# A change to a kernel

A Trainium2 kernel in Tile. Each change is traced through the code before it is run; then its result is given, and at the end why.

## The inputs

From the reference program:

~~~python
D_MODEL = 1024
BATCH = 1
SEQ = 512
DEPTH = 1
HEAD_DIM = 64
N_DIFF_HEADS = 4
DIFF_V_DIM = 2 * HEAD_DIM
N_SB_HEADS = 8
DIFF_QK_WIDTH = N_DIFF_HEADS * 2 * HEAD_DIM
DIFF_V_WIDTH = N_DIFF_HEADS * DIFF_V_DIM
SB_WIDTH = N_SB_HEADS * HEAD_DIM
MIX_WIDTH = DIFF_V_WIDTH + SB_WIDTH
QKV_WIDTH = 2 * DIFF_QK_WIDTH + DIFF_V_WIDTH + 3 * SB_WIDTH
QKV_SPLITS = (DIFF_QK_WIDTH, 2 * DIFF_QK_WIDTH, 2 * DIFF_QK_WIDTH + DIFF_V_WIDTH,
              2 * DIFF_QK_WIDTH + DIFF_V_WIDTH + SB_WIDTH,
              2 * DIFF_QK_WIDTH + DIFF_V_WIDTH + 2 * SB_WIDTH)
D_FF = 2816
CONV_WIDTH = 3
N_BUCKETS = 32
MAX_DISTANCE = 128
Q_BLOCK = 128
RMS_EPS = 1e-6
MIX_WIDTH_2 = D_MODEL
NSA_HEADS = MIX_WIDTH_2 // 2 // HEAD_DIM
NSA_KV_HEADS = 2
SWA_HEADS = MIX_WIDTH_2 // 2 // HEAD_DIM
SWA_KV_HEADS = 2
CMP_BLOCK = 32
CMP_STRIDE = 16
CMP_HIDDEN = 256
SEL_BLOCK = 64
SEL_TOPK = 16
SEL_Q_CHUNK = 64
NSA_WINDOW = 512
SWA_WINDOW = 128
BAND_BLOCK = 128
N_NSA_BRANCHES = 3
def setup_inputs(seed=0):
    out = dict(first_inputs(seed))
    for name, value in second_inputs(seed + 1).items():
        if name != "x":
            out[name + "_2"] = value
    return out
def setup_inputs(seed=0):
    import zlib
    import numpy as np
    out = dict(_drawn_inputs(seed))
    spreads = {}
    factors = {'lambda_q1': 3.721,
     'lambda_k1': 2.7,
     'lambda_q2': 64.0,
     'conv_b': 6.533,
     'cmp_k_pos_2': 27.021,
     'cmp_k_b1_2': 64.0,
     'cmp_v_b1_2': 21.551,
     'swa_sinks_2': 6.992}
    for name, (base, spread) in spreads.items():
        noise = np.random.default_rng([zlib.crc32(name.encode()), seed]).standard_normal(out[name].shape)
        drawn = base * np.exp(spread * noise) if base else spread * noise
        out[name] = jnp.asarray(drawn.astype(out[name].dtype))
    for name, factor in factors.items():
        out[name] = (out[name] * factor).astype(out[name].dtype)
    return out
~~~

## The kernel

This version passes the check below. Parts that the changes do not touch are left out, as marked.

~~~python
import math
from contextlib import ExitStack
import concourse.bass as bass
import concourse.tile as tile
from concourse import mybir
F32 = mybir.dt.float32
F32R = mybir.dt.float32r
AF = mybir.ActivationFunctionType
ALU = mybir.AluOpType
AX = mybir.AxisListType
PSUM = bass.MemoryType.PSUM
P = 128
T = 512
D = 1024
NT = T // P
KD = D // P
FF = 2816
KF = FF // P
EPS = 1e-6
NEG = -1e30
LAM_INIT = 0.8 - 0.6
N_BUCKETS = 32
C_CAUSAL = 0
C_DIST = P
C_BAND = C_DIST + 512
C_CMP = C_BAND + 256
C_CMASK = C_CMP + 4 * 32
C_SLOPE = C_CMASK + 32
C_END = C_SLOPE + 8
E_COLS = 640
def f32(ap):
    return ap.bitcast(F32)
def bcast_rows(ap, n):
    return bass.AP(tensor=ap.tensor, offset=ap.offset, ap=[[0, P], [1, n]])
class Core:
    def __init__(self, tc, stack):
        self.tc, self.nc = tc, tc.nc
        pool = lambda name, bufs=1, **kw: stack.enter_context(tc.tile_pool(name=name, bufs=bufs, **kw))
        self.const = pool("const")
        self.wp = pool("weights")
        self.HT = pool("hidden").tile([P, 2, 2, KD, 256], F32R, name="HT")
        self.np = pool("norm")
# ... lines 43 to 48 left out
    def share(self, **uses):
        self.uses = {u: list(b) for u, b in uses.items()}
    def turn(self, use):
        i = self.uses[use].pop(0)
        self.uses[use].append(i)
        return i
    def bank(self, use, shape=None, dtype=F32):
        if isinstance(use, str):
            i = self.turn(use)
        else:
            i, use = use, "n"
        return self.ps.tile(shape or [P, 512], dtype, tag=f"bank{i}", bufs=1, name="ps_" + use)
    def fetch(self, src, r0, nk, cols):
        n = sum(c[1] for c in cols)
        st = self.wp.tile([P, nk, n], F32, tag="stage", bufs=2, name="stage")
        v = src.rearrange("(k p) n -> p k n", p=P)
        at = 0
        for c0, m in cols:
            self.nc.sync.dma_start(st[:, :, at:at + m], v[:, r0:r0 + nk, c0:c0 + m])
            at += m
        return st
    def split(self, src, ft=None, lo_on=None):
        shape = list(src.shape)
        if ft:
            hi, lo = (ft.tile(shape, F32R, tag="ft", bufs=self.nft, name=x) for x in ("xhi", "xlo"))
        else:
            hi = self.wp.tile(shape, F32R, tag="whi", bufs=3, name="whi")
            lo = self.wp.tile(shape, F32R, tag="wlo", bufs=3, name="wlo")
        self.nc.scalar.copy(hi, src)
        (lo_on or self.lo_on).tensor_sub(lo, src, f32(hi))
        return hi, lo
    def halves(self, src, n, pool):
        hi = pool.tile([P, 512], F32R, tag="hl", bufs=self.nhl, name="th")
        lo = pool.tile([P, 512], F32R, tag="hl", bufs=self.nhl, name="tl")
        self.nc.scalar.copy(hi[:, :n], src)
        self.nc.vector.tensor_sub(lo[:, :n], src, f32(hi[:, :n]))
        return hi, lo
    def mm3(self, out, a, b, first, last, **kw):
        mm = self.nc.tensor.matmul
        mm(out, a[0], b[0], start=first, stop=False, **kw)
        mm(out, a[0], b[1], start=False, stop=False, **kw)
        mm(out, a[1], b[0], start=False, stop=last, **kw)
    def align(self):
        self.np.tile([P, 8], F32, name="fill")
    def small(self, shape, name):
        return self.np.tile(shape, F32, tag="small" + name, bufs=3, name=name)
    def rstd(self, ss, n, width, times=None):
        nc = self.nc
        ms = self.small([P, n], f"ms{n}")
        if times is None:
            nc.vector.tensor_scalar(ms, ss, 1.0 / width, EPS, op0=ALU.mult, op1=ALU.add)
        else:
            nc.vector.scalar_tensor_tensor(ms, times, EPS, times, op0=ALU.mult, op1=ALU.mult)
            nc.vector.scalar_tensor_tensor(ms, ss, 1.0 / width, ms, op0=ALU.mult, op1=ALU.add)
        r = self.small([P, n], f"rs{n}")
        nc.gpsimd.tensor_tensor(r, ms, self.minus_half[:, :n], op=ALU.pow)
        return r
    def behind(self, *marks):
        stack = ExitStack()
        for m in marks:
            if m in self.marks:
                stack.enter_context(self.tc.issue_after(self.marks[m]))
        return stack
    def row_rstd(self, src, junk, mark=None):
        nc = self.nc
        s2 = self.small([P, 2], "s2")
        for u in range(2):
            i = nc.scalar.activation(junk[u], src[u], AF.Square, scale=D ** -0.5, accum_out=s2[:, u:u + 1])
        self.marks[mark] = i.ins
        ms = self.small([P, 1], "ms")
        nc.vector.scalar_tensor_tensor(ms, s2[:, 0:1], s2[:, 1:2], self.eps, op0=ALU.add, op1=ALU.add)
        r = self.small([P, 1], "r")
        nc.gpsimd.tensor_tensor(r, ms, self.minus_half[:, :1], op=ALU.pow)
        return r
    def norm_rows(self, src, gain, then=None, mark=None):
        nc = self.nc
        h = self.np.tile([P, D], F32, tag="rows", bufs=4, name="rows")
        r = self.row_rstd([src[:, 0:512], src[:, 512:]], [h[:, 0:512], h[:, 512:]], f"{mark}x")
        for u in range(2):
            c = slice(u * 512, (u + 1) * 512)
            g = gain[u] if isinstance(gain, list) else gain[:, c]
            self.marks[f"{mark}r"] = nc.vector.scalar_tensor_tensor(h[:, c], src[:, c], r, g, op0=ALU.mult, op1=ALU.mult).ins
            if then:
                then(u, h)
        return h
    def norm_to_hidden(self, src, gain, t, banks=("t", "t")):
        nc = self.nc
        def then(u, h):
            q = self.bank(banks[u], [P, 4, P])
            for k in range(4):
                nc.tensor.transpose(q[:, k, :], h[:, (u * 4 + k) * P:(u * 4 + k + 1) * P], self.ident)
            hi, lo = (self.HT[:, t // 2, i, u * 4:u * 4 + 4, t % 2 * P:t % 2 * P + P] for i in range(2))
            self.marks[f"{t}h"] = nc.scalar.copy(hi, q).ins
            self.marks[f"{t}l"] = nc.vector.tensor_sub(lo, q, f32(hi)).ins
        self.norm_rows(src, gain, then, t)
    def hidden(self, part, k, c):
        if c.stop - c.start > 256:
            return self.HT[:, :, part, k, :]
        return self.HT[:, c.start // 256, part, k, c.start % 256:(c.stop - 1) % 256 + 1]
    def gain(self, ap):
        g = self.np.tile([P, D], F32, tag="gain", bufs=2, name="gain")
        self.nc.sync.dma_start(g, bcast_rows(ap, D))
        return g
    def post_norm_add(self, banks, gain, x, r, t):
        nc = self.nc
        y = [self.np.tile([P, 512], F32, tag="half", bufs=2, name="y") for _ in range(2)]
        for u in range(2):
            c = slice(u * 512, (u + 1) * 512)
            nc.vector.scalar_tensor_tensor(y[u], banks[u], r, gain[:, c], op0=ALU.mult, op1=ALU.mult)
            e = nc.vector if u else nc.gpsimd
            self.marks[f"{t}a"] = e.tensor_add(x[:, c], x[:, c], y[u]).ins
    def columns(self, w, tag="mm"):
        q = self.bank(tag)
        self.columns_of(q, w, slice(0, T), True)
        return q
    def columns_of(self, q, w, c, first):
        out = q.rearrange("p (a b) -> p a b", a=2) if c.stop - c.start > 256 else q[:, c]
        for k in range(KD):
            self.mm3(out, (w[0][:, k, :], w[1][:, k, :]), [self.hidden(i, k, c) for i in range(2)],
                     first and k == 0, k == KD - 1, skip_group_check=True)
    def parts(self, src, nk, c0, order, spare=None):
        for k0 in order:
            n = min(4, nk - k0)
            st = self.fetch(src, k0, n, [(c0, 512)])
            for j in range(0, n, 2):
                last = k0 == order[-1] and j + 2 == n
                yield k0 + j, self.split(st[:, j:j + 2, :], spare if last else None)
    def rows(self, banks, aT, parts, tiles, first, last, by_tile=1):
        steps = []
        for k, w in parts:
# ... lines 179 to 187 left out
            steps = []
    def out_rows(self, aT, src, nk, finish, first=None, order=None, spare=None):
        first = first or self.uses["t"] + self.uses["o"]
        rest = [i for i in range(8) if i not in first]
# ... lines 192 to 200 left out
        for _ in range((nk + 1) // 2 - keep if keep else 0):
            self.rows(b, aT, [next(parts)], range(NT), 0, nk - 1)
        self.share(t=first[2:], mm=(rest[0], first[0]), s=(rest[1], first[1]), o=rest[2:])
        load, begin, finish, hold = finish
        for tiles in ((0, 1), (2, 3)):
# ... lines 206 to 215 left out
    def head_norm(self, o, nsub, width, gcol, out, pool, times=None, banks=("t", "t")):
# ... lines 217 to 220 left out
        sq = pool.tile([P, NT * nsub, width], F32, tag="hn", bufs=3, name="sq")
# ... lines 222 to 226 left out
        nat = pool.tile([P, NT * nsub, width], F32, tag="hn", bufs=3, name="nat")
# ... lines 228 to 235 left out
def make_consts(cx, I):
    nc = cx.nc
    cp = cx.const
    cx.ident = cp.tile([P, P], F32, name="ident")
    nc.sync.dma_start(cx.ident, I["identity"])
    cx.c = cp.tile([P, C_END], F32, name="c")
    cx.dist = cx.c[:, C_DIST:C_DIST + 512]
    cx.band = cx.c[:, C_BAND:C_BAND + 256]
    mh = cp.tile([P, 8], F32, name="mh")
    nc.vector.memset(mh, -0.5)
    cx.minus_half = mh
    cx.eps = cp.tile([P, 1], F32, name="eps")
    nc.vector.memset(cx.eps, EPS)
    cx.junk = cp.tile([P, 512], mybir.dt.bfloat16, name="junk")
    cx.minus_one = cp.tile([P, 1], F32, name="m1")
    nc.vector.memset(cx.minus_one, -1.0)
def diff_tables(cx, I, pool):
    nc = cx.nc
    m = pool.tile([P, 4, P], F32, tag="e", bufs=cx.ne, name="m")
    nc.sync.dma_start(m, I["squares"])
    r = pool.tile([P, 4, P], F32R, name="squares_r")
    nc.vector.tensor_copy(r[:, 0], cx.ident)
    nc.vector.tensor_copy(r[:, 1:], m[:, 1:])
    cx.ident_r, cx.strict_r, cx.cum_r, cx.one_r = (r[:, i] for i in range(4))
    flip = pool.tile([P, P], F32R, name="flip")
    nc.vector.tensor_copy(flip, m[:, 0])
    tab = pool.tile([N_BUCKETS, 4], F32, name="tab")
    nc.sync.dma_start(tab, I["rel_bias"])
    tabs = pool.tile([N_BUCKETS, 2, 4], F32R, name="tabs")
    nc.vector.tensor_copy(tabs[:, 0], tab)
    nc.vector.tensor_sub(tabs[:, 1], tab, f32(tabs[:, 0]))
    e = cx.np.tile([N_BUCKETS, E_COLS], F32, tag="rows", bufs=4, name="e")
    nc.sync.dma_start(e, I["buckets"])
    er = cx.np.tile([N_BUCKETS, E_COLS], F32R, tag="rows", bufs=4, name="er")
    nc.vector.tensor_copy(er, e)
    vec = cx.np.tile([8, E_COLS], F32, tag="rows", bufs=4, name="vec")
# ... lines 272 to 275 left out
    scratch = cx.dram.tile([8, E_COLS], F32, name="scratch")
    nc.sync.dma_start(scratch, vec)
    def band(h):
        b = pool.tile([P, 512], F32, tag="band", bufs=2, name="band")
        q = cx.bank("o")
        for x in range(2):
            rev = cx.np.tile([P, 512], F32R, tag="half", bufs=2, name="rev")
            v = scratch[4 * x + h:4 * x + h + 1, :]
            nc.gpsimd.dma_start(rev, bass.AP(tensor=v.tensor, offset=v.offset, ap=[[1, P], [1, 512]]))
            nc.tensor.matmul(q, flip, rev, start=x == 0, stop=x == 1)
        nc.vector.tensor_copy(b[:, :384], q[:, :384])
        nc.vector.tensor_add(b[:, 384:], q[:, 384:], cx.c[:, C_CAUSAL:C_CAUSAL + P])
        return b
    lv = cx.np.tile([P, 4, 64], F32, tag="rows", bufs=4, name="lv")
    for i, n in enumerate(("lambda_q1", "lambda_k1", "lambda_q2", "lambda_k2")):
        nc.sync.dma_start(lv[:, i, :], bcast_rows(I[n], 64))
    nc.vector.tensor_mul(lv[:, 0:4:2, :], lv[:, 0:4:2, :], lv[:, 1:4:2, :])
    ls = pool.tile([P, 16], F32, name="ls")
    nc.vector.tensor_reduce(ls[:, 0:2], lv[:, 0:4:2, :], axis=AX.X, op=ALU.add)
    nc.scalar.activation(ls[:, 0:2], ls[:, 0:2], AF.Exp)
    nc.vector.tensor_sub(ls[:, 2:3], ls[:, 0:1], ls[:, 1:2])
    nc.vector.tensor_scalar(ls[:, 2:3], ls[:, 2:3], LAM_INIT, -1.0, op0=ALU.add, op1=ALU.mult)
    return band, ls[:, 2:3]
def stack_q(cx, q, r, pool, scale, t=None):
    nc = cx.nc
    a, b = slice(64 * r, 64 * r + 64), slice(64 - 64 * r, 128 - 64 * r)
    if t is None:
        t = pool.tile([P, T], F32R, tag="q", bufs=cx.nq, name="qs")
    nc.scalar.activation(t[a], q[a], AF.Copy, scale=scale)
    nc.vector.scalar_tensor_tensor(t[b], q[a], scale, f32(t[a]), op0=ALU.mult, op1=ALU.subtract)
    return t
def stack_k(cx, q, r, pool):
    nc = cx.nc
    a, b = slice(64 * r, 64 * r + 64), slice(64 - 64 * r, 128 - 64 * r)
    u = pool.tile([P, T], F32R, tag="k", bufs=cx.nk, name="ka")
    v = pool.tile([P, T], F32R, tag="k", bufs=cx.nk, name="kb")
    nc.scalar.copy(u[a], q[a])
    nc.vector.tensor_sub(u[b], q[a], f32(u[a]))
    nc.gpsimd.dma_start(v[0:64], u[64:128])
    nc.gpsimd.dma_start(v[64:128], u[0:64])
    return u, v
def sb_head(cx, Q, K, v, h, pool):
# ... lines 318 to 320 left out
    at = cx.turn("z")
# ... lines 322 to 325 left out
    for u, (tag, blocks) in enumerate(units):
# ... lines 327 to 336 left out
        e = pool.tile([P, 512], F32, tag="e", bufs=cx.ne, name="e")
        nc.scalar.activation(e[:, :n], q[:, :n], AF.Abs)
        nc.scalar.activation(e[:, :n], e[:, :n], AF.Exp, scale=-1.0)
        nc.scalar.activation(e[:, :n], e[:, :n], AF.Ln, bias=1.0)
        nc.vector.scalar_tensor_tensor(e[:, :n], q[:, :n], 0.0, e[:, :n], op0=ALU.max, op1=ALU.add)
        hi = pool.tile([P, 512], F32R, tag="hl", bufs=cx.nhl, name="sph")
        lo = pool.tile([P, 512], F32R, tag="hl", bufs=cx.nhl, name="spl")
        nc.vector.tensor_copy(hi[:, :n], e[:, :n])
        (nc.gpsimd if u in SB_SP else nc.vector).tensor_sub(lo[:, :n], e[:, :n], f32(hi[:, :n]))
        z.append((q, n))
        sp.append((hi, lo))
    for u, (q, n) in enumerate(z):
        for s in sp[u]:
# ... lines 350 to 362 left out
    for u, (tag, blocks) in enumerate(units):
        q, n = z[u]
        a = pool.tile([P, 512], F32, tag="e", bufs=cx.ne, name="a")
# ... lines 366 to 368 left out
        hi = pool.tile([P, 512], F32R, tag="hl", bufs=cx.nhl, name="ah")
        lo = pool.tile([P, 512], F32R, tag="hl", bufs=cx.nhl, name="al")
        nc.vector.tensor_copy(hi[:, :n], a[:, :n])
        (nc.gpsimd if u in SB_A else nc.vector).tensor_sub(lo[:, :n], a[:, :n], f32(hi[:, :n]))
        for j, q0, nq, c in blocks:
            vj = v[j // 2][:, j % 2, h]
# ... lines 375 to 378 left out
def row_pair(cx, i0, pool, name):
    if i0 and cx.wide_rows:
        t = rows_tile(cx, name, F32)
        return pair_views([t[:, 0], t[:, 1]], i0)
    tiles = [pool.tile([P, cx.e_cols], F32, tag="e", bufs=cx.ne, name=name) for _ in range(1 if i0 == 0 else 2)]
    return pair_views(tiles, i0)
def pair_views(x, i0):
    if i0 == 0:
        return x[0][:, 0:P], x[0][:, P:3 * P]
    return [y[:, :(i0 + i + 1) * P] for i, y in enumerate(x)]
def neg_logits(cx, p, q, bias, scale, low):
    cx.nc.vector.tensor_tensor_reduce(out=p, in0=q, in1=bias, scale=-scale, scalar=3e38,
                                      op0=ALU.add, op1=ALU.min, accum_out=low)
def logits(cx, Q, K, i0):
    q = pair_views([cx.bank("s") for _ in range(1 if i0 == 0 else 2)], i0)
    for i in range(2):
        t = i0 + i
        for s, kk in enumerate(K):
            cx.nc.tensor.matmul(q[i], Q[:, t * P:(t + 1) * P], kk[:, 0:(t + 1) * P], start=t != 1 and s == 0, stop=s == 1,
                                skip_group_check=True)
    return q
def diff_head(cx, Q, K, v, h, band, lam, pool):
# ... lines 401 to 404 left out
    st = pool.tile([P, 2, 2, NT], F32, tag="dst", bufs=3, name="dst")
    for i0 in (0, 2):
        e = []
        for m in range(2):
            e.append(row_pair(cx, i0, pool, "p"))
            for i, x, q in zip((i0, i0 + 1), e[m], logits(cx, Q[m], K[m], i0)):
                low, tot = st[:, m, 0, i:i + 1], st[:, m, 1, i:i + 1]
                neg_logits(cx, x, q, band[:, 512 - (i + 1) * P:], 1.0, low)
                nc.scalar.activation(x, x, AF.Exp, scale=-1.0, bias=low, accum_out=tot)
        c = pool.tile([P, 2], F32, tag="dc", bufs=4, name="dc")
        nc.vector.reciprocal(c, st[:, 1, 1, i0:i0 + 2])
        nc.vector.scalar_tensor_tensor(c, c, lam, st[:, 0, 1, i0:i0 + 2], op0=ALU.mult, op1=ALU.mult)
        for i, x, y in zip((0, 1), *e):
            if i0 + i in DIFF_POOL:
                nc.gpsimd.tensor_tensor(y, y, c[:, i:i + 1].to_broadcast([P, (i0 + i + 1) * P]), op=ALU.mult)
                nc.gpsimd.tensor_add(x, x, y)
            else:
                nc.vector.scalar_tensor_tensor(x, y, c[:, i:i + 1], x, op0=ALU.mult, op1=ALU.add)
        for j0, hi, lo in transposed_pair(cx, e[0], i0 + 1, pool):
            for j in range(j0, min(j0 + 2, i0 + 2)):
                n = P if j == i0 + 1 else 256
                cc = slice((j - j0) * 256, (j - j0) * 256 + n)
                for vv, aa in ((0, hi), (1, hi), (0, lo)):
                    mm(o[:, (i0 + 2) * P - n:(i0 + 2) * P], v[vv][:, j, h * P:(h + 1) * P], aa[:, cc],
# ... lines 429 to 431 left out
def transposed_pair(cx, p, i, pool):
    for j0 in range(0, i + 1, 2):
        q = cx.bank("t")
        n = 0
        for j in (j0, j0 + 1):
            for r in range(1 if j == i else 0, 2):
                cx.nc.tensor.transpose(q[:, n:n + P], p[r][:, j * P:(j + 1) * P], cx.ident)
                n += P
        yield (j0,) + cx.halves(q[:, :n], n, pool)
def natural(cx, src, c0, out):
    nc = cx.nc
    st = cx.fetch(src, 0, KD, [(c0, 256)])
    banks = [cx.bank("mm", [P, 2, 256]) for _ in range(2)]
    for k0 in range(0, KD, 4):
        w = cx.split(st[:, k0:k0 + 4, :])
        for kk in range(4):
            for t in range(NT):
                k, c = k0 + kk, slice(t * P, (t + 1) * P)
                cx.mm3(banks[t // 2][:, t % 2, :], [cx.hidden(i, k, c) for i in range(2)],
                       (w[0][:, kk, :], w[1][:, kk, :]), k == 0 and t % 2 == 0, k == KD - 1,
                       skip_group_check=True)
    for t in range(NT):
        q = banks[t // 2][:, t % 2, :].rearrange("p (h d) -> p h d", h=4)
        nc.scalar.copy(out[0][t], q)
        nc.vector.tensor_sub(out[1][t], q, f32(out[0][t]))
LAST = 3
ADD_HOLD = ('1h',)
KEEP = 2
KEEP8 = 0
KEEP_O = 2
ADD = 1
DIFF_POOL = (1, 3)
SB_SP = ()
SB_A = ()
WIDE = True
NSA_REC = ()
NSA_POOL = (0, 1, 2)
WIN_POOL = (0, 1, 2, 3)
MIX_BUFS = (8, 12, 6, 8)
ATT_BUFS = (6, 11, 6, 9)
PLAN_1 = [{'mm': (0, 1), 's': (2, 3), 't': (4, 5), 'o': (6, 7), 'n': (0,)}, '+p', 'start', '+v', 'tables', 'v0', {'mm': (0, 1), 'z': (2, 3, 4, 5, 6, 7), 'o': (6, 7), 'n': (3, 6)}, 'S0', 'S1', 'S2', 'S3', 'v1', 's2', 'ns0', 'b1', '+p', 'S4', 's3', 'S5', 'ns1', 'S6', 'S7', 'd0', 'ns2', 'b0', 'd1', 'ns3', 'd2', 'w0', {'mm': (0,), 's': (2, 3), 't': (4, 5, 1), 'o': (6, 7), 'n': (0,)}, '+v', 'w1', {'mm': (0, 1), 's': (2, 3, 4), 't': (5, 6), 'o': (7,), 'n': (0,)}, 'b2', 'D0', 'd3', {'mm': (0, 1), 's': (2, 3), 't': (4, 5), 'o': (6, 7), 'n': (0,)}, 'nd0', 'D1', {'mm': (0, 1), 's': (2, 3), 't': (4, 5), 'o': (6, 7), 'n': (0,)}, 'nd1', 'D2', 'nd2', 'b3', 'D3', '+p', {'n': (3,)}, 'nd3']
OWN_1 = (4, 5, 6, 7)
FIRST_1 = ((1, 6, 7, 2), (4, 0))
def attention_1(cx, I, first, finish):
    nc, tc = cx.nc, cx.tc
    w = I["w_qkv"][0]
    with tc.tile_pool(name="att1", bufs=1, reuse_waits="tile") as pool:
        cx.nq, cx.nk, cx.ne, cx.nhl = ATT_BUFS
        cx.e_cols = 512
        cx.wide_rows = False
        gd = pool.tile([P, 1], F32, name="gd")
        nc.sync.dma_start(gd, I["diff_subln"].rearrange("o d -> d o"))
        nc.vector.tensor_scalar(gd, gd, 1.0 - LAM_INIT, None, op0=ALU.mult)
        gs = pool.tile([P, 1], F32, name="gs")
        for r in range(2):
            nc.sync.dma_start(gs[64 * r:64 * r + 64], I["sb_norm"].rearrange("o d -> d o"))
        own = [tuple(pool.tile([P, T], F32R, tag="mix", bufs=8, name="mix") for _ in range(2)) for _ in range(4)]
        view = mix_view(cx)
# ... lines 490 to 493 left out
        def stacks(n, q, k):
            for out, st, bank in ((Q, lambda b, r: stack_q(cx, b, r, pool, 0.125), q), (K, lambda b, r: stack_k(cx, b, r, pool), k)):
                if bank is not None:
                    out.setdefault(n, []).extend(st(bank, r) for r in range(2))
        def start():
            first.append(cx.fetch(w, 0, KD, [(1536 + P, P)]))
            ww = [cx.split(st, lo_on=e) for st, e in zip(first, (nc.gpsimd, nc.gpsimd, None))]
            banks = [cx.bank(i) for i in ("mm", "s", "mm")]
            for c in (slice(0, 256), slice(256, T)):
                for q, wi in zip(banks, ww):
                    cx.columns_of(q, wi, c, c.start == 0)
            stacks("s0", banks[0], None)
            stacks("s0", None, banks[1])
            stacks("s1", banks[2], None)
            stacks("s1", None, cx.columns(cx.split(cx.fetch(w, 0, KD, [(2048 + P, P)]))))
        def project(n):
            c0, c1 = (1536, 2048) if n[0] == "s" else (0, 512)
            c = int(n[1]) * P
            st = cx.fetch(w, 0, KD, [(c0 + c, P), (c1 + c, P)])
            stacks(n, cx.columns(cx.split(st[:, :, :P])), None)
            stacks(n, None, cx.columns(cx.split(st[:, :, P:])))
        def value(n):
            where, tag, bufs = {"v": (cx.np, "rows", 4), "w0": (pool, "v", 2), "w1": (cx.np, "gain", 2)}[n if n[0] == "w" else "v"]
            if n[0] == "v":
                v[n] = [where.tile([P, 2, 4, 2, 64], F32R, tag=tag, bufs=bufs, name="v") for _ in range(2)]
                out = [[v[n][t // 2][:, t % 2, :, i] for t in range(NT)] for i in range(2)]
            else:
                v[n] = [where.tile([P, NT, 256], F32R, tag=tag, bufs=bufs, name="v") for _ in range(2)]
                out = [[x[:, t].rearrange("p (h d) -> p h d", h=4) for t in range(NT)] for x in v[n]]
            natural(cx, w, (2560 if n[0] == "v" else 1024) + 256 * int(n[1]), out)
        def sb(h):
            p, r = h // 2, h % 2
            if r == 0:
                o[f"s{p}"] = pool.tile([P, T], F32, tag="hn", bufs=3, name="ot")
            b = sb_head(cx, Q[f"s{p}"][r], K[f"s{p}"][r], v[f"v{h // 4}"], h % 4, pool)
            c = slice(64 * r, 64 * r + 64)
            if ADD == 0:
                nc.vector.tensor_add(o[f"s{p}"][c], b[:64], b[64:])
            else:
                nc.scalar.copy(o[f"s{p}"][c], b[64 - 64 * r:128 - 64 * r])
                nc.vector.tensor_add(o[f"s{p}"][c], o[f"s{p}"][c], b[c])
        def diff(h):
            o[f"d{h}"] = pool.tile([P, T], F32, tag="hn", bufs=3, name="ot")
            b, z[f"d{h}"] = diff_head(cx, Q[f"d{h}"], K[f"d{h}"], v[f"w{h // 2}"], h % 2, z[f"b{h}"], z["lam"], pool)
            nc.scalar.copy(o[f"d{h}"], b)
        def norm(n):
            h = int(n[1])
            banks = (cx.turn("n"), cx.turn("n"))
            if n[0] == "s":
                cx.head_norm(o[n], 2, 64, gs, mix[4 + h], pool, banks=banks)
            else:
                cx.head_norm(o[n], 1, P, gd, mix[h], pool, z[n], banks)
        for x in PLAN_1:
            if isinstance(x, dict):
                cx.share(**x)
            elif x[0] == "+":
                cx.lo_on = nc.gpsimd if x[1] == "p" else nc.vector
            elif x == "start":
                start()
# ... lines 553 to 566 left out
        cx.lo_on = nc.vector
        cx.out_rows(lambda i, k, c: mix[k][i][:, c], I["w_o"][0], KD, finish(), *FIRST_1)
def mix_view(cx):
    v = cx.HT[:, 1].rearrange("p i k c -> p (i k c)").rearrange("p (k i c) -> p k i c", k=4, i=2)
    return [(v[:, k, 0, :], v[:, k, 1, :]) for k in range(4)]
def ffn(cx, w_in, w_out, pool, pair, finish):
    nc = cx.nc
    gT = (pool.tile([P, KF, T], F32R, tag="gh", name="gh"), pool.tile([P, KF, T], F32R, tag="gl", name="gl"))
    for f0 in range(0, KF, 2):
        st = [cx.fetch(w_in, 0, KD, [(c + f0 * P, 256)] if f0 else [(c, P), (c + P, P)]) for c in (0, FF)]
        runs = [((0, 1), slice(0, 256)), ((0, 1), slice(256, T))] if f0 == 0 else [((u,), slice(0, T)) for u in range(2)]
        w, banks = {}, {}
        for us, c in runs:
            for u in us:
                if u not in w:
                    w[u] = []
                    for i, x in enumerate(st):
                        with cx.behind(*(("1h", "1l") if f0 == 0 and u + i else ())):
                            w[u].append(cx.split(x[:, :, u * P:(u + 1) * P],
                                                 *((pool, nc.gpsimd) if f0 + u == 1 and i else ())))
                    banks[u] = [cx.bank(tag) for tag in ("mm", "s")]
                for q, ww in zip(banks[u], w[u]):
                    cx.columns_of(q, ww, c, c.start == 0)
                if c.stop < T:
                    continue
                f = f0 + u
                g = pair(f, *banks[u])
                nc.scalar.copy(gT[0][:, f, :], g)
                nc.vector.tensor_sub(gT[1][:, f, :], g, f32(gT[0][:, f, :]))
    cx.out_rows(lambda i, k, c: gT[i][:, k, c], w_out, KF, finish, spare=pool)
def conv_pair(cx, I, pool):
    nc = cx.nc
    nf = 2 * KF
    nat = pool.tile([nf, 4, P], F32, tag="ft", bufs=cx.nft, name="cnat")
    nc.sync.dma_start(nat[:, 0:3, :], I["conv_w"][0].rearrange("c (f p) -> f c p", p=P))
    nc.sync.dma_start(nat[:, 3, :], I["conv_b"][0].rearrange("(f p) -> f p", p=P))
    q = cx.bank("t", [P, 4, P])
    for i in range(4):
        nc.tensor.transpose(q[:, i, :nf], nat[:, i, :], cx.ident[:nf, :nf])
    col = pool.tile([P, 4, nf], F32, name="ccol")
    nc.vector.tensor_copy(col, q[:, :, :nf])
    def conv(u, f, a):
        nc.scalar.activation(a, u, AF.Identity, scale=col[:, 2, f:f + 1], bias=col[:, 3, f:f + 1])
        for s in (1, 2):
            nc.vector.scalar_tensor_tensor(a[:, s:], u[:, :T - s], col[:, 2 - s, f:f + 1], a[:, s:],
                                           op0=ALU.mult, op1=ALU.add)
        return a
    def pair(f, gate, up):
        t = pool.tile([P, 2, T], F32, tag="ft", bufs=cx.nft, name="conv")
        a, b = conv(gate, f, t[:, 0]), conv(up, KF + f, t[:, 1])
        nc.scalar.activation(a, a, AF.Gelu_apprx_tanh)
        nc.vector.tensor_mul(a, a, b)
        return a
    return pair
def silu_pair(cx, pool):
    nc = cx.nc
    def pair(f, gate, up):
        a = pool.tile([P, 2, T], F32, tag="ft", bufs=cx.nft, name="silu")[:, 0]
        nc.scalar.activation(a, gate, AF.Silu)
        nc.vector.tensor_mul(a, a, up)
        return a
    return pair
def second_layers(cx, I, pool):
    st = cx.np.tile([P, 512], F32, tag="half", bufs=2, name="w2")
    v = st[:, :256].rearrange("p (n k d) -> p n k d", n=2, k=2)
    for n, which in enumerate("kv"):
        cx.nc.sync.dma_start(v[:, n], I[f"cmp_{which}_w2_2"][0].rearrange("(k p) d -> p k d", p=P))
    hi, lo = (pool.tile([P, 2, 2, 64], F32R, name="w2" + x) for x in "hl")
    cx.nc.scalar.activation(hi, v, AF.Copy, scale=0.5)
    cx.nc.vector.scalar_tensor_tensor(lo, v, 0.5, f32(hi), op0=ALU.mult, op1=ALU.subtract)
    return [(hi[:, n], lo[:, n]) for n in range(2)]
def positions(cx, I, pool):
    nc = cx.nc
    q = cx.bank("mm")
    pos = pool.tile([P, 2, 16], F32, name="pos")
    for n, which in enumerate("kv"):
        nat = cx.np.tile([P, 512], F32, tag="half", bufs=2, name="cpos")[:16, :P]
        nc.sync.dma_start(nat, I[f"cmp_{which}_pos_2"][0].rearrange("(m i) d -> m (i d)", i=2))
        nc.tensor.transpose(q[:, n * 16:n * 16 + 16], nat, cx.ident[:16, :16])
    nc.vector.tensor_copy(pos.rearrange("p n m -> p (n m)"), q[:, :32])
    return pos
def rows_tile(cx, name, dt):
    return cx.np.tile([P, 2, 512], dt, tag="rows", bufs=4, name=name)
def pairs(cx, bank):
    Z = rows_tile(cx, "Z", F32)
    for g in range(2):
        src = bank[64 * g:64 * g + 64]
        cx.nc.scalar.copy(Z[0:64, g, :], src)
        cx.nc.vector.tensor_copy(Z[64:128, g, 0:T - 1], src[:, 1:])
    return Z
def blocks(cx, Z, pos):
    nc = cx.nc
    zp = rows_tile(cx, "zp", F32)
    out = [cx.np.tile([P, 8, 2, 64], F32R, tag=tag, bufs=bufs, name="zs") for tag, bufs in (("rows", 4), ("gain", 2))]
    nc.gpsimd.memset(zp, 0.0)
    for s in range(2):
        zv = zp[:, s].rearrange("p (m g c) -> p m g c", m=8, g=2)
# ... lines 664 to 671 left out
def compress(cx, I, which, z, w2, pool, kc):
    nc = cx.nc
    H = cx.bank("o")
# ... lines 675 to 687 left out
    b1 = cx.np.tile([P, 512], F32, tag="half", bufs=2, name="b1")[:64, :256]
    b = I[f"cmp_{which}_b1_2"]
    nc.sync.dma_start(b1, bass.AP(tensor=b.tensor, offset=b.offset, ap=[[0, 64], [1, 256]]))
    hs = cx.np.tile([P, 512], F32, tag="half", bufs=2, name="hs")[:64, :256]
    nc.vector.tensor_add(hs, H[:64, :256], b1)
    nc.vector.tensor_add(hs, hs, H[64:, :256])
    u = b1
    nc.scalar.activation(u, hs, AF.Square)
    nc.vector.tensor_scalar(u, u, 0.044715, 1.0, op0=ALU.mult, op1=ALU.add)
    nc.vector.tensor_mul(u, u, hs)
    nc.scalar.activation(u, u, AF.Tanh, scale=(2.0 / math.pi) ** 0.5)
    nc.vector.scalar_tensor_tensor(hs, u, 1.0, hs, op0=ALU.add, op1=ALU.mult)
    q, o = H[:, 256:384], H[:, 384:512]
    for u in range(2):
        nc.tensor.transpose(q[:, u * 64:(u + 1) * 64], hs[:, u * P:(u + 1) * P], cx.ident[:64, :64])
    n = 1 if which == "k" else 4
    hh, hl = (cx.np.tile([P, 512], F32R, tag="half", bufs=2, name=x)[:, :128 * n]
# ... lines 705 to 726 left out
def cmp_attention(cx, Q, g, KC, gate, pool):
    nc = cx.nc
    mm = nc.tensor.matmul
    PT = cx.np.tile([P, 2, T], F32R, tag="gain", bufs=2, name="pct")
    hs = slice(4 * g, 4 * g + 4)
    shape = [P, 2, 4, 32]
    slope = cx.c[:, None, C_SLOPE + 4 * g:C_SLOPE + 4 * g + 4, None].to_broadcast(shape)
    dist = cx.c[:, C_CMP:C_CMP + 128].rearrange("p (i c) -> p i c", i=NT)
    for i0 in range(0, NT, 2):
        q = cx.bank("s", [P, 2, 4, 64])
# ... lines 737 to 741 left out
        p = pool.tile([P, cx.e_cols], F32, tag="e", bufs=cx.ne, name="pc")[:, :256]
# ... lines 743 to 745 left out
        m = pool.tile([P, 8], F32, tag="cm", bufs=4, name="cm")
        nc.vector.tensor_reduce(m, p3, axis=AX.X, op=ALU.max)
        nc.vector.tensor_sub(p3, p3, m[:, :, None].to_broadcast([P, 8, 32]))
        nc.gpsimd.tensor_mul(p4, p4, slope)
        nc.scalar.activation(p, p, AF.Exp)
        s = pool.tile([P, 8], F32, tag="cm", bufs=4, name="cs")
        nc.vector.tensor_reduce(s, p3, axis=AX.X, op=ALU.add)
        nc.vector.reciprocal(s, s)
        s4 = s.rearrange("p (i r) -> p i r", i=2)
        nc.vector.tensor_mul(s4, s4, gate[:, i0:i0 + 2, hs, 0])
        if i0 == 0:
            nc.vector.tensor_mul(p4[:, 0], p4[:, 0], cx.c[:, None, C_CMASK:C_CMASK + 32].to_broadcast([P, 4, 32]))
        nc.gpsimd.tensor_mul(p3, p3, s[:, :, None].to_broadcast([P, 8, 32]))
        b = cx.bank("t", [P, 2, P])
        for i in range(2):
            nc.tensor.transpose(b[:, i, :], p[:, i * P:(i + 1) * P], cx.ident)
        c = slice(i0 * P, (i0 + 2) * P)
        bf = b.rearrange("p i q -> p (i q)")
        nc.scalar.copy(PT[:, 0, c], bf)
        nc.vector.tensor_sub(PT[:, 1, c], bf, f32(PT[:, 0, c]))
    return PT
PLAN = ['R', 'V', 'bk', 'ek', 'Q0', 'bv', 'S', 'ev', 'B', 'W2', 'W0', {'mm': (1,), 's': (2, 3), 't': (4, 5, 0), 'o': (6, 7)}, 'T', 'Q4', 'C0', 'W4', '+p', 'N2', {'mm': (1,), 's': (2, 3), 't': (4, 5, 0), 'o': (6, 7)}, 'N0', 'W6', {'s': (2, 3), 't': (4, 5, 0, 1), 'o': (6, 7)}, '+v', 'C1', 'N4', {'s': (2, 3), 't': (4, 5, 0, 1), 'o': (6, 7)}, 'N6']
FIRST = ((1, 6, 7, 2), (4, 0))
def exec_step(x, L, cx, QB):
# ... lines 770 to 772 left out
    if x[0] == "+":
        cx.lo_on = cx.nc.gpsimd if x[1] == "p" else cx.nc.vector
        return
    n, a = x[0], x[1:]
# ... lines 777 to 784 left out
    elif n == 'R': L['raw']()
    elif n == 'b': L['begin'](a)
    elif n == 'e': L['end'](a)
    else: raise ValueError(x)
def mixer(cx, I, finish):
# ... lines 790 to 792 left out
    with tc.tile_pool(name="mixer", bufs=1, reuse_waits="tile") as pool:
        cx.nq, cx.nk, cx.ne, cx.nhl = MIX_BUFS
        cx.e_cols = 528
        cx.wide_rows = WIDE
        sink = pool.tile([P, 8], F32, name="sink")
        nc.sync.dma_start(sink, bcast_rows(I["swa_sinks_2"], 8))
        nsink = pool.tile([P, 8], F32, name="nsink")
        nc.vector.tensor_scalar(nsink, sink, -1.0, None, op0=ALU.mult)
        KC = pool.tile([P, 2, 2, 32], F32R, name="KC")
        VC = pool.tile([P, 2, 2, 64], F32R, name="VC")
        def proj(c0):
            st = cx.fetch(w, 0, KD, [(c0, 256)])
            for u in range(2):
                yield cx.columns(cx.split(st[:, :, u * P:(u + 1) * P]))
        def keys(c0):
            st = cx.fetch(w, 0, KD, [(c0, 128)])
            q = cx.columns(cx.split(st))
            return [stack_k(cx, q, g, pool) for g in range(2)]
        def queries(c0, n0, rows=False):
            Q = []
            for q in proj(c0):
                t = rows_tile(cx, "qs", F32R) if rows else None
                Q += [stack_q(cx, q, r, pool, scale(n0 + len(Q) + r), t[:, r] if rows else None) for r in range(2)]
            return Q
        scale = lambda h: 0.125 * 2.0 ** (h + 1)
        st = cx.fetch(w, 0, KD, [(1816, 128)]), cx.fetch(w, 0, KD, [(1304, 256)])
        ww = [cx.split(st[0])] + [cx.split(st[1][:, :, u * P:(u + 1) * P]) for u in range(2)]
        banks = [cx.bank(i) for i in ("mm", "s", "mm")]
        for c in (slice(0, 256), slice(256, T)):
            for q, wi in zip(banks, ww):
                cx.columns_of(q, wi, c, c.start == 0)
        KB = [stack_k(cx, banks[0], g, pool) for g in range(2)]
        QB = [stack_q(cx, banks[1 + h // 2], h % 2, pool, scale(h)) for h in range(4)]
        cx.share(mm=(0, 1), s=(2, 3), t=(4, 5), o=(6, 7))
        V = pool.tile([P, NT, 6, 2, 64], F32R, name="V")
        gate = pool.tile([P, NT, 8, 3], F32, name="gate")
        def values():
# ... lines 830 to 832 left out
            for k0 in range(0, KD, 4):
                st = cx.fetch(w, k0, 4, cols)
                for j in (0, 2):
                    ww = cx.split(st[:, j:j + 2, :])
                    for kk in range(2):
                        k = k0 + j + kk
                        for t in range(NT):
                            c = slice(t * P, (t + 1) * P)
                            cx.mm3(banks[t][:, :nv], [cx.hidden(i, k, c) for i in range(2)],
                                   (ww[0][:, kk, :], ww[1][:, kk, :]), k == 0, k == KD - 1)
            for t in range(NT):
                for o, n, c in ((0, 4, 0), (4, 2, 280)):
                    src = banks[t][:, c:c + 64 * n].rearrange("p (b d) -> p b d", b=n)
                    nc.scalar.copy(V[:, t, o:o + n, 0], src)
                    nc.vector.tensor_sub(V[:, t, o:o + n, 1], src, f32(V[:, t, o:o + n, 0]))
                nc.scalar.activation(gate[:, t].rearrange("p h b -> p (h b)"), banks[t][:, 256:280], AF.Exp, scale=-1.0)
            nc.vector.tensor_scalar(gate, gate, 1.0, None, op0=ALU.add)
            nc.vector.reciprocal(gate, gate)
        own = [tuple(pool.tile([P, T], F32R, tag="mix", bufs=8, name="mix") for _ in range(2)) for _ in range(4)]
        view = mix_view(cx)
        mix = own[:2] + view[:2] + own[2:] + view[2:]
        def put(o, s, r):
            c = slice(64 * r, 64 * r + 64)
            nc.scalar.copy(s[c], o[64 - 64 * r:128 - 64 * r])
            nc.vector.tensor_add(s[c], s[c], o[c])
        def put_pair(s, dst):
            nc.scalar.copy(dst[0], s)
            nc.gpsimd.tensor_sub(dst[1], s, f32(dst[0]))
        def pv(o, v, p, first=False):
            mm(o, v.rearrange("k x d -> k (x d)"), p[0], start=first, stop=False, skip_group_check=True)
            mm(o[:64], v[:, 0], p[1], start=False, stop=False, skip_group_check=True)
        def window(h):
# ... lines 865 to 867 left out
            stat = pool.tile([P, 2, 2, NT], F32, tag="stat", bufs=4, name="stat")
            for i in range(NT):
# ... lines 870 to 877 left out
                p = pool.tile([P, cx.e_cols], F32, tag="e", bufs=cx.ne, name="pw")[:, :514].rearrange("p (r c) -> p r c", r=2)
                nc.gpsimd.tensor_copy(p[:, :, n], nsink[:, h:h + 2])
                for r in range(2):
                    nc.vector.tensor_tensor_reduce(
                        out=p[:, r, :n], in0=q[:, r, :n], in1=cx.band[:, 256 - n:], scale=-2.0 ** -(h + r + 1),
                        scalar=nsink[:, h + r:h + r + 1], op0=ALU.add, op1=ALU.min, accum_out=low[:, r:r + 1])
                for r in range(2):
                    nc.scalar.activation(p[:, r, :n + 1], p[:, r, :n + 1], AF.Exp, scale=-1.0, bias=low[:, r:r + 1],
                                         accum_out=tot[:, r:r + 1])
                nc.vector.reciprocal(tot, tot)
                if i in WIN_POOL:
                    nc.gpsimd.tensor_tensor(p[:, :, :n], p[:, :, :n], tot[:, :, None].to_broadcast([P, 2, n]), op=ALU.mult)
                else:
                    for r in range(2):
                        nc.vector.tensor_scalar(p[:, r, :n], p[:, r, :n], tot[:, r:r + 1], None, op0=ALU.mult)
                ps += [p[:, :, j * P:(j + 1) * P] for j in range(nb)]
                if i % 2 == 0:
# ... lines 895 to 904 left out
            s = cx.np.tile([P, 512], F32, tag="half", bufs=2, name="s")
# ... lines 906 to 908 left out
        def nsa_pair(h):
            s = cx.np.tile([P, 512], F32, tag="half", bufs=2, name="s")
            for r in range(2):
                nsa(h + r, s)
            put_pair(s, mix[h // 2])
        def nsa(h, s):
            g, r, slope = h // 4, h % 4, 2.0 ** -(h + 1)
            o = cx.bank("o")
            c = slice(32 * r, 32 * r + 32)
            for b, name in enumerate(("slc", "win")):
                stat = pool.tile([P, 2, 4], F32, tag="stat", bufs=4, name="stat")
                for i0 in (0, 2):
                    low, tot = stat[:, 0, i0:i0 + 2], stat[:, 1, i0:i0 + 2]
                    ps = row_pair(cx, i0, pool, "p")
                    for i, p, q in zip((i0, i0 + 1), ps, logits(cx, Q[h], K[name][g], i0)):
                        n = (i + 1) * P
                        neg_logits(cx, p, q, cx.dist[:, 512 - n:], slope, low[:, i - i0:i - i0 + 1])
                        nc.scalar.activation(p, p, AF.Exp, scale=-1.0, bias=low[:, i - i0:i - i0 + 1],
                                             accum_out=tot[:, i - i0:i - i0 + 1])
                    if i0 // 2 in NSA_REC:
                        nc.vector.reciprocal(tot, tot)
                    else:
                        nc.gpsimd.tensor_tensor(tot, tot, cx.minus_one.to_broadcast([P, 2]), op=ALU.pow)
                    nc.gpsimd.tensor_tensor(tot, tot, gate[:, i0:i0 + 2, h, b + 1], op=ALU.mult)
                    for i, p in zip((i0, i0 + 1), ps):
                        t = tot[:, i - i0:i - i0 + 1]
                        if i in NSA_POOL:
                            nc.gpsimd.tensor_tensor(p, p, t.to_broadcast([P, (i + 1) * P]), op=ALU.mult)
                        else:
                            nc.vector.tensor_scalar(p, p, t, None, op0=ALU.mult)
                    for j0, hi, lo in transposed_pair(cx, ps, i0 + 1, pool):
                        for j in range(j0, min(j0 + 2, i0 + 2)):
                            n = P if j == i0 + 1 else 256
                            cc = slice((j - j0) * 256, (j - j0) * 256 + n)
                            pv(o[:, (i0 + 2) * P - n:(i0 + 2) * P], V[:, j, 2 * b + g], (hi[:, cc], lo[:, cc]), b + i0 + j == 0)
            pv(o, VC[c, g], [PT[g][c, x, :] for x in range(2)])
            put(o, s, h % 2)
        K, Q, PT, z, mlp = {}, {}, {}, {}, {}
        def load_queries(h, rows=False):
            for i, q in enumerate(queries(64 * h, h, rows)):
                Q[h + i] = q
        def raw():
            z["pos"], z["w2"] = positions(cx, I, pool), second_layers(cx, I, pool)
            z["k"], z["v"] = (pairs(cx, q) for q in proj(512))
        def begin(n):
            i = "kv".index(n)
            mlp[n] = compress(cx, I, n, blocks(cx, z[n], z["pos"][:, i]), z["w2"][i], pool, (KC, VC)[i])
            next(mlp[n])
        def end(n):
            for _ in mlp[n]:
                pass
        def cmp(g):
            PT[g] = cmp_attention(cx, [Q[4 * g + r] for r in range(4)], g, KC, gate, pool)
        for step in PLAN:
            exec_step(step, locals(), cx, QB)
        cx.lo_on = nc.vector
        cx.out_rows(lambda i, k, c: mix[k][i][:, c], I["w_mix_out_2"][0], KD, finish(), *FIRST)
def body(tc, I, out, upto=9):
    nc = tc.nc
    x_in = I["x"][0].rearrange("(t p) d -> t p d", p=P)
    x_out = out[0].rearrange("(t p) d -> t p d", p=P)
    with ExitStack() as stack:
        cx = Core(tc, stack)
        nc.scalar.preload_act_table_set("natural_log_exp_and_others")
        with tc.tile_pool(name="xin", bufs=1) as pool:
            xt = [pool.tile([P, D], F32, name=f"xt{t}") for t in range(NT)]
            row = cx.np.tile([P, D], F32, tag="gain", bufs=2, name="row")[0:1]
            ones = pool.tile([1, P], F32, name="ones")
            nc.vector.memset(ones, 1.0)
            for u in range(2):
                nc.sync.dma_start(xt[0][:, u * 512:(u + 1) * 512], x_in[0][:, u * 512:(u + 1) * 512])
            nc.scalar.dma_start(row, I["attn_pre_norm"])
            make_consts(cx, I)
            nc.sync.dma_start(xt[1], x_in[1])
            first = [cx.fetch(I["w_qkv"][0], 0, KD, [(c, P)]) for c in (1536, 2048)]
            for t in (2, 3):
                nc.sync.dma_start(xt[t], x_in[t])
            nc.sync.dma_start(cx.c, I["consts"])
            g = [cx.bank("o") for _ in range(2)]
            for u in range(2):
                nc.tensor.matmul(g[u], ones, row[:, u * 512:(u + 1) * 512], start=True, stop=True)
            for t in range(NT):
                cx.norm_to_hidden(xt[t], g, t)
        xd = cx.dram.tile([NT, P, D], F32, name="xd")
        def loader(src):
            def load(t):
                x = cx.np.tile([P, D], F32, tag="rows", bufs=4, name="x")
                nc.sync.dma_start(x, src[t])
                return x
            return load
        def leave(t, x, g, last, free):
            if last == 2:
                def then(u, h):
                    c = slice(u * 512, (u + 1) * 512)
                    nc.sync.dma_start(x_out[t][:, c], h[:, c])
                cx.norm_rows(x, g, then)
                return
            if not last:
                cx.norm_to_hidden(x, g, t, free)
            nc.scalar.dma_start((x_out if last else xd)[t], x)
        def post(src, g, g2, last):
            def begin(t, banks):
                return cx.row_rstd(banks, [cx.junk] * 2, f"{t}b")
            def finish(t, x, banks, free, r):
                cx.post_norm_add(banks, g, x, r, t)
                leave(t, x, g2, last, free)
            return loader(src), begin, finish, ("1l",)
        def add(scale, g, last):
            def finish(t, x, banks, free, r):
                for u in range(2):
                    c = slice(u * 512, (u + 1) * 512)
                    i = nc.vector.scalar_tensor_tensor(x[:, c], banks[u], scale, x[:, c], op0=ALU.mult, op1=ALU.add)
                cx.marks[f"{t}a"] = i.ins
                leave(t, x, g, last, free)
            return loader(xd), lambda t, banks: cx.marks.pop(f"{t}b", None), finish, ADD_HOLD
        attention_1(cx, I, first, lambda: post(x_in, cx.gain(I["attn_post_norm"]), cx.gain(I["ffn_pre_norm"]), upto == 0))
        if upto == 0:
            return
        cx.align()
        cx.nft = 3
        with tc.tile_pool(name="ffn0", bufs=1, reuse_waits="tile") as pool:
            g, g2 = cx.gain(I["ffn_post_norm"]), cx.gain(I["ffn1_norm_2"])
            ffn(cx, I["w_up"][0], I["w_down"][0], pool, conv_pair(cx, I, pool), post(xd, g, g2, upto == 1))
        if upto == 1:
            return
        with tc.tile_pool(name="ffn1", bufs=1, reuse_waits="tile") as pool:
            g = cx.gain(I["mix_norm_2"])
            ffn(cx, I["ffn1_w_in_2"][0], I["ffn1_w_out_2"][0], pool, silu_pair(cx, pool), add(0.5, g, upto == 2))
        if upto == 2:
            return
        mixer(cx, I, lambda: add(1.0, cx.gain(I["ffn2_norm_2"]), upto == 3))
        if upto == 3:
            return
        with tc.tile_pool(name="ffn2", bufs=1, reuse_waits="tile") as pool:
            g = cx.gain(I["final_norm_2"])
            ffn(cx, I["ffn2_w_in_2"][0], I["ffn2_w_out_2"][0], pool, silu_pair(cx, pool), add(0.5, g, 2))
_INS = [
    "x", "attn_pre_norm", "w_qkv", "lambda_q1", "lambda_k1", "lambda_q2", "lambda_k2", "diff_subln", "sb_norm",
    "rel_bias", "w_o", "attn_post_norm", "ffn_pre_norm", "w_up", "conv_w", "conv_b", "w_down", "ffn_post_norm",
    "ffn1_norm_2", "ffn1_w_in_2", "ffn1_w_out_2", "mix_norm_2", "w_mix_in_2", "cmp_k_pos_2", "cmp_k_w1_2",
    "cmp_k_b1_2", "cmp_k_w2_2", "cmp_v_pos_2", "cmp_v_w1_2", "cmp_v_b1_2", "cmp_v_w2_2", "swa_sinks_2",
    "w_mix_out_2", "ffn2_norm_2", "ffn2_w_in_2", "ffn2_w_out_2", "final_norm_2",
]
def shape_constants():
    import numpy as np
    p, q = np.arange(P)[:, None], np.arange(P)[None, :]
    c = np.zeros((P, C_END), np.float32)
    m = np.stack([p + q == P - 1, np.where(p >= q, NEG, 0.0), np.where(p >= q, -1.0, 0.0),
                  np.full((P, P), -1.0)], 1).astype(np.float32)
    c[:, C_CAUSAL:C_CAUSAL + P] = np.where(q > p, NEG, 0.0)
    far = -3e32
    d = p - (np.arange(512)[None, :] - 384)
    c[:, C_DIST:C_DIST + 512] = np.where(d >= 0, -d, far)
    d = p - (np.arange(256)[None, :] - 128)
    c[:, C_BAND:C_BAND + 256] = np.where((d >= 0) & (d < 128), -d, far)
    d = p[:, :, None] + P * np.arange(4)[None, :, None] - (16 * np.arange(32) + 31)[None, None, :]
    ok = (d >= 0) & (np.arange(32) < 31)[None, None, :]
    c[:, C_CMP:C_CMP + 128] = np.where(ok, -d, far).reshape(P, 128)
    c[:, C_CMASK:C_CMASK + 32] = ok[:, 0]
    c[:, C_SLOPE:] = 2.0 ** -np.arange(1, 9)
    n = 511 - np.arange(E_COLS)
    nf = np.maximum(n, 1).astype(np.float32)
    half = N_BUCKETS // 2
    large = half + (np.log(nf / np.float32(half)) / np.float32(math.log(128 / half)) * np.float32(half)).astype(np.int32)
    b = np.where(n < half, n, np.minimum(large, N_BUCKETS - 1))
    e = ((np.arange(N_BUCKETS)[:, None] == b[None, :]) & (n >= 0)[None, :]).astype(np.float32)
    return {"identity": (p == q).astype(np.float32), "consts": c, "squares": m, "buckets": e}
def kernel(**inputs):
    import numpy as np
    import concourse.bacc as bacc
    from concourse.bass_utils import run_bass_kernel_spmd
    nc = bacc.Bacc("TRN2", target_bir_lowering=False, num_devices=1)
    given = {n: np.ascontiguousarray(inputs[n]) for n in _INS}
    given.update(shape_constants())
    arrays, args = {}, {}
    for name, a in given.items():
        arrays[f"in_{name}_dram"] = a
        args[name] = nc.dram_tensor(f"in_{name}_dram", a.shape, mybir.dt.from_np(a.dtype), kind="ExternalInput").ap()
    out = nc.dram_tensor("out_0_dram", (1, T, D), F32, kind="ExternalOutput").ap()
    with tile.TileContext(nc, schedule_with_timeline_sim=True) as tc:
        body(tc, args, out)
# ... lines 1090 to 1092 left out
~~~

## The check

Each version is built for the chip and then run in the instruction-level simulator with its race detector on. The run must end, and the outputs must be finite and agree with the reference within bounds. A version can fail by a data race, a semaphore race, a deadlock, NaN or inf, wrong values, a read of memory that it has not written, or a refusal by the build. The simulator fills memory that was never written with NaN and refuses most reads of bytes that still belong to an earlier tile. Tile gives a tile its slot at its first write; tiles of one tag take their slots in the order in which the code first writes them, while other ready work may be reordered; a deadlock over slots is found when the kernel is built.

## Change 1, to the kernel above

~~~diff
--- before.py
+++ after.py
@@ -997,12 +997,6 @@
                 return x
             return load
         def leave(t, x, g, last, free):
-            if last == 2:
-                def then(u, h):
-                    c = slice(u * 512, (u + 1) * 512)
-                    nc.sync.dma_start(x_out[t][:, c], h[:, c])
-                cx.norm_rows(x, g, then)
-                return
             if not last:
                 cx.norm_to_hidden(x, g, t, free)
             nc.scalar.dma_start((x_out if last else xd)[t], x)
@@ -1021,6 +1015,33 @@
                 cx.marks[f"{t}a"] = i.ins
                 leave(t, x, g, last, free)
             return loader(xd), lambda t, banks: cx.marks.pop(f"{t}b", None), finish, ADD_HOLD
+        def last_add(g):
+            xs = []
+            s2 = [cx.np.tile([P, 2], F32, tag="ls2", bufs=NT, name="ls2") for _ in range(NT)]
+            def load(t):
+                if t == 0:
+                    for i in range(NT):
+                        xs.append(cx.np.tile([P, D], F32, tag="rows", bufs=4, name="x"))
+                        nc.sync.dma_start(xs[i], xd[i])
+                return xs[t]
+            def half(t, u, bank):
+                c = xs[t][:, u * 512:(u + 1) * 512]
+                nc.vector.scalar_tensor_tensor(c, bank, 0.5, c, op0=ALU.mult, op1=ALU.add)
+                nc.scalar.activation(cx.junk, c, AF.Square, scale=D ** -0.5, accum_out=s2[t][:, u:u + 1])
+                return c
+            def begin(t, banks):
+                c = half(t, 0, banks[0])
+                nc.vector.tensor_mul(c, c, g[:, :512])
+            def finish(t, x, banks, free, _):
+                c = half(t, 1, banks[1])
+                ms, r = cx.small([P, 1], "ms"), cx.small([P, 1], "r")
+                nc.vector.scalar_tensor_tensor(ms, s2[t][:, 0:1], s2[t][:, 1:2], cx.eps, op0=ALU.add, op1=ALU.add)
+                nc.gpsimd.tensor_tensor(r, ms, cx.minus_half[:, :1], op=ALU.pow)
+                nc.scalar.activation(x[:, :512], x[:, :512], AF.Copy, scale=r)
+                nc.vector.scalar_tensor_tensor(c, c, r, g[:, 512:], op0=ALU.mult, op1=ALU.mult)
+                nc.scalar.dma_start(x_out[t][:, :512], x[:, :512])
+                nc.sync.dma_start(x_out[t][:, 512:], x[:, 512:])
+            return load, begin, finish, ()
         attention_1(cx, I, first, lambda: post(x_in, cx.gain(I["attn_post_norm"]), cx.gain(I["ffn_pre_norm"]), upto == 0))
         if upto == 0:
             return
@@ -1041,7 +1062,7 @@
             return
         with tc.tile_pool(name="ffn2", bufs=1, reuse_waits="tile") as pool:
             g = cx.gain(I["final_norm_2"])
-            ffn(cx, I["ffn2_w_in_2"][0], I["ffn2_w_out_2"][0], pool, silu_pair(cx, pool), add(0.5, g, 2))
+            ffn(cx, I["ffn2_w_in_2"][0], I["ffn2_w_out_2"][0], pool, silu_pair(cx, pool), last_add(g))
 _INS = [
     "x", "attn_pre_norm", "w_qkv", "lambda_q1", "lambda_k1", "lambda_q2", "lambda_k2", "diff_subln", "sb_norm",
     "rel_bias", "w_o", "attn_post_norm", "ffn_pre_norm", "w_up", "conv_w", "conv_b", "w_down", "ffn_post_norm",
~~~

### Trace

**Step 1. The hunks.**
- Hunk 1 removes the `last == 2` branch of `leave`, which ran `norm_rows` and the `nc.sync` stores of `x_out`. It touches tag `rows` and the marks "Noner" and "Nonex".
- Hunk 2 adds `last_add(g)`: four `ls2` tiles [P, 2] (bufs=NT=4), four `rows` tiles (bufs=4), `cx.junk`, `small` tags `ms` and `r`, reads of `banks[0]` and `banks[1]`, reads of `xd`, and stores to `x_out` on two queues.
- Hunk 3 makes the final `ffn` pass `last_add(g)` in place of `add(0.5, g, 2)`.

**Step 2. Does anything still need the removed branch?** The remaining `leave` callers pass `upto == 0`, `upto == 1`, `upto == 2` or `upto == 3`. With `upto=9` all four are False, so `if not last` runs `norm_to_hidden` and the store goes to `xd`. None of them passes the integer 2. The removed `norm_rows(x, g, then)` was called with `mark=None`, so its marks were named "Nonex" and "Noner", which no printed `behind` names. The output is now written by the two new stores. For t = 0, 1, 2, 3 these cover columns 0:512 and 512:1024, the whole of `x_out`.

**Step 3. `load` and the `rows` slots.** At t=0 the loop appends four tiles, each [P, 1024] F32 = 4096 B, each written by `nc.sync.dma_start(xs[i], xd[i])`. The tag has four buffers. Can a fifth tile be wanted while these four are held? In the last `ffn`, `norm_rows` no longer runs, `rows_tile` belongs to the mixer, and the gain uses tag `gain`. So four tiles are the whole demand. The earlier occupants are the mixer's `x` and `h` tiles from its `finish`. Their last readers are the `xd` stores and the transposes, none of which waits on anything in the last feed-forward. No cycle over slots forms.

**Step 4. Who writes `xd` before these reads?** The mixer's `finish` runs `leave(..., False, free)`, which ends in `nc.scalar.dma_start(xd[t], x)` for every t. The Trainium skill's page "DMA: Bandwidth & Descriptors" says two DMAs are ordered only by waiting on the first one's completion semaphore. Both accesses go through the tile `xd`, whose read-after-write dependency gets that wait automatically. The last `ffn` writes no `xd`, so loading all four at once reads nothing that changes later.

**Step 5. Is `xs[t]` filled when `begin` uses it?** `half(t, 0, banks[0])` indexes `xs[t]`, and only `load(0)` fills `xs`. The lines of `out_rows` that order `load`, `begin` and `finish` are left out. `finish` receives `x`, so `load(t)` precedes `finish(t)`; whether it also precedes `begin(t)` cannot be read here. If it did not, the trace would stop on an index error. The printed lines do not show that, so the point stays as a residual risk. Likewise `hold` is now `()`: `behind()` with no marks gives an empty stack, though the line using `hold` is hidden.

**Step 6. Values, first tile.** `begin(0)`: c = 0.5·bank0 + x over columns 0:512. ACT squares c with `scale=D ** -0.5`, so the accumulated sum is Σc²/1024, into `s2[0][:, 0:1]`. Then DVE does c = c·g. Does the multiply overtake the square? It writes bytes that the square reads, a tracked write-after-read across engines, so it waits. `finish(0)`: columns 512:1024 get the same addition, and `s2[0][:, 1:2]` gets the second sum. `ms` = s2₀ + s2₁ + EPS: the operand order (in0, scalar, in1, in `row_rstd`'s form) adds all three. `r` = ms^-0.5. First half: (c·g)·r. Second half: (c·r)·g. Both equal the former normalization up to rounding. Tile 3 takes the same path with `s2[3]` and `xs[3]`; the middle trips differ only in t.

**Step 7. Are the operands legal?**
- `cx.junk` is bf16 [P, 512] against c [P, 512]; only the accumulator output matters. Its reuse lies on ACT alone, and the tracked write-after-write dependency on the tile orders it.
- `scalar_tensor_tensor(c, bank, 0.5, c)` has one PSUM input, within the one-PSUM-input rule.
- `nc.scalar.activation(..., AF.Copy, scale=r)` uses a [P, 1] SBUF scale. The skill's ScalarE page allows scale as an immediate or a per-partition pointer operand. The Trainium skill does mention special operand handling for Copy without detail, and no bias is passed.
- `nc.gpsimd.tensor_tensor(r, ms, ...)` touches SBUF only.
- `nc.scalar.dma_start` and `nc.sync.dma_start` write plain F32 with no cast.

**Step 8. `ls2` and the small tiles.** Four `ls2` objects are created before `ffn` and first written in `begin(t)`. Four tiles on four slots need no reuse. Both columns are written before `ms` reads them: column 0 in `begin`, column 1 in `finish`. `ms` and `r` use tags `smallms` and `smallr` with three buffers. Tile 3 reuses tile 0's slot, and tile 0's readers depend on nothing later.

**Step 9. Space.** Common tiles, in bytes per partition: weights 16384 + 12288 + 12288 = 40960; HT 32768; rows 16384; gain 8192; half 4096; the `small` tags about 672 plus fill 32; const 512 + 4256 + 32 + 32 + 1024 + 32 = 5888. That is 108992. The first `ffn` adds gT 90112, ft 12288 and ccol 704, giving 212096. The limit is about 208 KiB = 212992. `ls2` adds 4 × 32 = 128, giving 212224. The printed attention tiles come to 103424 (212544 with `ls2`), the mixer's to about 103232 (212352). A few hundred bytes remain at the tightest, less whatever `small` tiles the hidden parts of `head_norm` make, for instance 192 B. The sum fits on the printed lines, narrowly.

**Step 10. PSUM and stores.** `banks[0]` is read once in `begin` and `banks[1]` once in `finish`, each by DVE after the matmul chain through tracked tiles. The earlier `post.begin` read both banks at the same point, so the accumulation is already issued there. The scalar-queue store of `x[:, :512]` reads what ACT wrote; a DMA needs a completion wait even from its own engine, and the tracked dependency on the tile supplies it. The sync store waits on DVE in the same way. Nothing overwrites `xs` afterwards.

**Step 11. Weighing.** No certain fault was found. The riskiest new access is `tensor_mul(c, c, g[:, :512])` rewriting the half row that the ACT square reads; the tracked dependency on `c` closes it. What remains open is the hidden order of `load` against `begin` and the narrow space margin; neither is shown to fail. The forecast is a pass.

Verdict before the run: it passes the check (chance of passing: 86 in 100).

### Result

The version passed the check. It also gave the right result on a Trainium2 chip.

## Why change 1 passed

A near version deadlocked:

~~~text
DeadlockException: Deadlock detected!
Tile ls2_11051 (needed by I-13204, InstActivation from kernel.py::1029) is waiting for a slot of tag 'ls2' (without tag= or offset=, a tile's tag is its name) of pool 'norm' (bufs=1); all of that tag's slots are held by ls2_11050.
If the tiles on a line above must be live at the same time, raise bufs= for their tag or give some of them another tag.
  line 1108, in kernel: with tile.TileContext(nc, schedule_with_timeline_sim=True) as tc:
~~~

From that version to this one:

~~~diff
--- before.py
+++ after.py
@@ -1017,13 +1017,14 @@
             return loader(xd), lambda t, banks: cx.marks.pop(f"{t}b", None), finish, ADD_HOLD
         def last_add(g):
-            xs = f32(cx.HT[:, 0].rearrange("p i k c -> p (i k c)")).rearrange("p (t d) -> p t d", t=NT)
-            s2 = [cx.np.tile([P, 2], F32, name="ls2") for _ in range(NT)]
+            xs = []
+            s2 = [cx.np.tile([P, 2], F32, tag="ls2", bufs=NT, name="ls2") for _ in range(NT)]
             def load(t):
                 if t == 0:
                     for i in range(NT):
-                        nc.sync.dma_start(xs[:, i], xd[i])
-                return xs[:, t]
+                        xs.append(cx.np.tile([P, D], F32, tag="rows", bufs=4, name="x"))
+                        nc.sync.dma_start(xs[i], xd[i])
+                return xs[t]
             def half(t, u, bank):
-                c = xs[:, t, u * 512:(u + 1) * 512]
+                c = xs[t][:, u * 512:(u + 1) * 512]
                 nc.vector.scalar_tensor_tensor(c, bank, 0.5, c, op0=ALU.mult, op1=ALU.add)
                 nc.scalar.activation(cx.junk, c, AF.Square, scale=D ** -0.5, accum_out=s2[t][:, u:u + 1])
~~~

The place where it could most easily have broken is the statistics tile. `last_add` makes four [P, 2] tiles named `ls2` in one list, and each must stay live from the `half(t, 0, ...)` that fills column 0 to the `finish(t, ...)` that reads both columns. The line that keeps it right is `cx.np.tile([P, 2], F32, tag="ls2", bufs=NT, name="ls2")`, which gives four tiles four slots.

The near version wrote `cx.np.tile([P, 2], F32, name="ls2")`. Its tag was then the name, and pool 'norm' has bufs=1. The message says `ls2_11051`, needed by an `InstActivation`, waits for the slot that `ls2_11050` holds. Counted from the second diff's header, line 1029 of the near version is the `AF.Square` with `accum_out=s2[t][:, u:u + 1]`. It wants the next row tile's sums while the previous tile's are still held; that it comes before the previous tile's `finish` is inferred, as those lines of `out_rows` are left out. The rule comes from the message: tiles of one tag that must be live together need that many bufs.

The near version also kept the rows in `cx.HT[:, 0]`. The message names only `ls2`, so what that placement would have done is not run. Here the rows take four `rows` tiles on `bufs=4`, filled at `t == 0`, and no later printed code in the last feed-forward asks for a fifth.

The trace in hindsight. Step 8 decided it: "Four tiles on four slots need no reuse", closed by `bufs=NT`; step 3 does the same for `rows`. The forecast for the build and simulator was right.

Step 9 totals only printed tiles; its sums recount to 212096, 212224 and 108992, but hidden tiles of `head_norm` and others are a guess there. The pass settles the space, and also the open doubt of step 5 about `load` before `begin`, which rested on left-out lines of `out_rows`. Step 10's "the accumulation is already issued there" rests on those lines too.

When a change makes several tiles in a loop or list that stay live across a split `begin`/`finish`, count those live at once against `bufs` of their tag, remembering that an untagged tile's tag is its name and that a tile without its own `bufs=` takes the pool's.
